# A change to a kernel

A Trainium2 kernel in raw Bass. Each change is traced through the code before it is run; then its result is given, and at the end why.

## The inputs

From the reference program:

~~~python
D_MODEL = 1024
BATCH = 1
SEQ = 512
DEPTH = 1
HGRN_HEADS = 4
HGRN_DK = 128
HGRN_DV = 128
HGRN_WIDTH = HGRN_HEADS * HGRN_DV
HGRN_CHUNK = 64
ATT_HEADS = 8
ATT_DH = 64
ATT_WIDTH = ATT_HEADS * ATT_DH
IDX_HEADS = 8
IDX_DIM = 64
TOPK_MAX = 256
Q_BLOCK = 128
N_BUCKETS = 32
MAX_DISTANCE = 128
MIX_WIDTH = HGRN_WIDTH + ATT_WIDTH
FFN_HIDDEN = -(-8 * D_MODEL // (3 * 256)) * 256
EPS = 1e-6
PROJ_SIZES = (HGRN_HEADS * HGRN_DK,
              HGRN_HEADS * HGRN_DK,
              HGRN_WIDTH,
              HGRN_WIDTH,
              ATT_WIDTH,
              ATT_WIDTH,
              ATT_WIDTH,
              IDX_HEADS * IDX_DIM,
              IDX_DIM,
              IDX_HEADS)
PROJ_TOTAL = sum(PROJ_SIZES)
PROJ_SPLITS = tuple(int(v) for v in np.cumsum(PROJ_SIZES)[:-1])
kernel_name = "hymba_hgrn2_dsa_sandwich_block"
_drawn_inputs = setup_inputs
def setup_inputs(seed: int = 0) -> dict:
    key = jax.random.key(seed)
    ks = jax.random.split(key, 14)
    f32 = jnp.float32
    n = lambda k, shape, s: jax.random.normal(k, shape, f32) * s
    return {
        "x": n(ks[0], (BATCH, SEQ, D_MODEL), 1.0),
        "w_in": n(ks[1], (DEPTH, D_MODEL, PROJ_TOTAL), D_MODEL ** -0.5),
        "lb_logits": n(ks[2], (DEPTH + 1, HGRN_HEADS * HGRN_DK), 0.5),
        "hgrn_gnorm": 1.0 + n(ks[3], (DEPTH, HGRN_DV), 0.1),
        "rel_bias": n(ks[4], (N_BUCKETS, ATT_HEADS), 0.5),
        "w_o": n(ks[5], (DEPTH, MIX_WIDTH, D_MODEL), MIX_WIDTH ** -0.5),
        "norm_pre_mix": 1.0 + n(ks[6], (DEPTH, D_MODEL), 0.1),
        "norm_post_mix": 1.0 + n(ks[7], (DEPTH, D_MODEL), 0.1),
        "norm_pre_ffn": 1.0 + n(ks[8], (DEPTH, D_MODEL), 0.1),
        "norm_post_ffn": 1.0 + n(ks[9], (DEPTH, D_MODEL), 0.1),
        "w_gate": n(ks[10], (DEPTH, D_MODEL, FFN_HIDDEN), D_MODEL ** -0.5),
        "w_up": n(ks[11], (DEPTH, D_MODEL, FFN_HIDDEN), D_MODEL ** -0.5),
        "w_down": n(ks[12], (DEPTH, FFN_HIDDEN, D_MODEL), FFN_HIDDEN ** -0.5),
    }
def setup_inputs(seed=0):
    import zlib
    import numpy as np
    out = dict(_drawn_inputs(seed))
    spreads = {}
    factors = {}
    for name, (base, spread) in spreads.items():
        noise = np.random.default_rng([zlib.crc32(name.encode()), seed]).standard_normal(out[name].shape)
        drawn = base * np.exp(spread * noise) if base else spread * noise
        out[name] = __import__('jax').numpy.asarray(drawn.astype(out[name].dtype))
    for name, factor in factors.items():
        out[name] = (out[name] * factor).astype(out[name].dtype)
    return out
~~~

## The kernel

This version passes the check below. Parts that the changes do not touch are left out, as marked.

~~~python
from contextlib import ExitStack
import numpy as np
import concourse.bass as bass
from concourse import mybir
P = 128
F32 = mybir.dt.float32
F32R = mybir.dt.float32r
U32 = mybir.dt.uint32
ALU = mybir.AluOpType
ACT = mybir.ActivationFunctionType
HEADS_A, DK = 4, 128
HEADS_B, DH = 8, 64
TOPK_MAX = 256
N_BUCKETS, MAX_DISTANCE = 32, 128
EPS = 1e-6
# ... lines 16 to 25 left out
def hymba_layer(nc, x, w_in, lb_logits, hgrn_gnorm, rel_bias, w_o, norm_pre_mix, norm_post_mix,
                norm_pre_ffn, norm_post_ffn, w_gate, w_up, w_down, onehot, out):
    _, S, D = x.shape
    F = w_gate.shape[2]
    TB = S // P
    KT = D // P
    FT = F // P
    W = HEADS_A * DK
    TOP = min(TOPK_MAX, S // 4)
    assert (S, D, W, TB, KT, FT, TOP) == (512, 1024, 512, 4, 8, 22, 128)
# ... lines 36 to 42 left out
    x2_d = nc.dram_tensor("x2_aside", [P, TB * D], F32, kind="Internal").ap()
# ... lines 44 to 50 left out
    for c in range(FT // 2):
        chunks += [("gate", c), ("up", c)]
    J_DN = len(chunks)
    chunks += [("down", c) for c in range(FT // 2)]
# ... lines 55 to 61 left out
    for g, (j, kind, c, m) in enumerate(groups):
# ... lines 63 to 72 left out
    TURN_LAG, PV_LAG = 3, 5
    unit_order = [(0, h) for h in range(HEADS_B - 2)] + [(1, h) for h in range(5)] + [(0, HEADS_B - 2), (0, HEADS_B - 1)]
    unit_order += [(1, h) for h in range(5, HEADS_B)] + [(b, h) for b in range(2, TB) for h in range(HEADS_B)]
    LAST_KEYS = unit_order.index((0, HEADS_B - 2))
    BESIDE = {len(groups) - 2: (4, range(4)), len(groups) - 1: (3, range(4, 9))}
    COPY_FIRST = (LAST_KEYS - 2, LAST_KEYS)
    SB = [j for j in range(J_FF + 4, J_DN)]
    NS = len(SB)
    S_HI = CH + 3 * 512
# ... lines 82 to 92 stand in the diff
        def sem(name):
            return ctx.enter_context(nc.semaphore(name))
        PS = ctx.enter_context(nc.psum_tensor("PS", [P, 8, 512], F32))
        with ExitStack() as low:
            hT_f = low.enter_context(nc.sbuf_tensor("hT_f", [P, 2 * KT * S], F32))
        hT_hi = sb("hT_hi", [P, KT, S], F32R)
        hT_lo = sb("hT_lo", [P, KT, S], F32R)
        with ExitStack() as low:
            W_f = low.enter_context(nc.sbuf_tensor("W_f", [P, 6, CH], F32))
# ... lines 102 to 106 left out
        N1, N2 = FT * 2 * S, 7936
# ... lines 108 to 110 left out
        with ExitStack() as low:
            low.enter_context(nc.sbuf_tensor("A1_front", [P, 6144], F32))
            QK = low.enter_context(nc.sbuf_tensor("QK", [P, 3, HEADS_B, S], F32R))
        with ExitStack() as low:
            low.enter_context(nc.sbuf_tensor("A1_most", [P, 18432], F32))
            w_x = low.enter_context(nc.sbuf_tensor("w_x", [P, 2, CH], F32R))
        ff_lo = sb("ff_lo", [P, FT, S], F32R)
# ... lines 118 to 129 left out
        ss = sb("ss", [P, 40])
        ms = sb("ms", [P, 40])
# ... lines 132 to 177 left out
        mixed, shared = A2[:, 5120:5632], A2[:, 5632:5888]
        fraw = [a1(f * S, S) for f in range(FT)]
        xsum = a1(4096, 2048).rearrange("p (k t) -> p k t", k=KT)
        SC = {1: A2[:, 6144:6400], 2: A2[:, 6400:6784], 3: A2[:, 6784:7296]}
        gain_out = A2[:, 6144:7168]
        raw_ikw = A2[:, 7296:7296 + KT * IKW]
        Bh = A2[:, 0:4096].rearrange("p (h c) -> p h c", h=HEADS_B)
        T_HI = {1: s_t[:, 0, :], 2: s_t[:, 1, :], 3: w_lo[:, 1, 0:1024], 4: A2_r[:, 5888:6912]}
        T_LO = {1: s_t[:, 2, :], 2: s_t[:, 3, :], 3: w_lo[:, 1, 1024:2048], 4: A2_r[:, 6912:7936]}
# ... lines 187 to 193 stand in the diff
        s_x = [sem(f"x_landed{t}") for t in range(TB)]
        s_gin = sem("gain_in_landed")
        s_ones = sem("row_of_ones")
        s_gps0 = sem("gain_in_psum")
        s_small = sem("small_landed")
        s_raw = [sem(f"raw_landed{i}") for i in range(2)]
        s_ikw = sem("ikw_raw_landed")
        s_raw_half = sem("first_w_half_landed")
        s_hi_half = sem("first_w_hi_half")
# ... lines 203 to 209 left out
        s_sqh = sem("square_of_last_half")
        s_ss = sem("sumsq_ready")
        s_rs = sem("rstd_ready")
        s_pool = sem("pool_chain")
        s_dve = sem("dve_chain")
# ... lines 215 to 280 left out
        s_fr = sem("ff_raw_ready")
# ... lines 282 to 302 left out
        s_dsum = sem("down_sums_ready")
        s_dhi = sem("down_hi_ready")
        s_dlo = sem("down_lo_ready")
        s_step = sem("down_step_done")
        s_acc = sem("first_sweep_products")
        s_u = sem("first_sweep_copied")
        s_join = sem("first_sweep_joined")
        s_go = sem("gain_out_landed")
        s_dn = sem("down_psum")
        s_fin = sem("final_ready")
# ... lines 313 to 325 left out
            n = (g - first_group["f"]) * KT - 6
            return range(min(max(n, 0), DOTS), min(max(n + KT, 0), DOTS))
        def level_bank(l, p):
            return 4 + 2 * (l % 2) + p
        def last_of_chunk(g):
            return g + 1 == len(groups) or groups[g + 1][0] != groups[g][0]
        def evacuated(eng, g):
            eng.wait_ge(s_ev[g % 4], g // 4 + 1)
# ... lines 334 to 340 stand in the diff
            n = (unit_order[u][0] + 1) * P
            eng.wait_ge(s_ptp, u + 1)
            if u >= 2:
                eng.wait_ge(s_pv, u - 1)
            copy(PT[u % 2][:, 0:n], PS[:, 2 + u % 2, 0:n]).then_inc(s_pts[u % 2], 1)
        def used(eng, j):
            if j < J_WO:
                eng.wait_ge(s_proj, sum(g[0] <= j for g in groups))
# ... lines 349 to 412 left out
        def kept(c):
            if c < 4:
                rows = hT_f[:, 4096 * (c // 2) + 1024 * (c % 2):4096 * (c // 2) + 1024 * (c % 2 + 1)]
                return rows.rearrange("p (k n) -> p k n", k=2)[:, :, S // 2:S]
            return a1(11264 + S_HI + 512 * (c - 4), 512).rearrange("p (k n) -> p k n", k=2)
        def pieces(t):
            return t.rearrange("p (k n) -> p k n", n=256)
        def down_landed(eng, d):
            eng.wait_ge(s_dw[d % 4], sum(32 if STEPS[e][0] == "one" else 16 for e in range(d % 4, d + 1, 4)))
        def steps_done(eng, n):
            if n == NB:
# ... lines 424 to 429 stand in the diff
            return ring3(n).rearrange("p (k c) -> p k c", k=KT)
        def block_lo(n):
            return ring3_lo(n).rearrange("p (k c) -> p k c", k=KT)
        def block_hi(n):
            return s_w[:, n % 2 * S_HI:n % 2 * S_HI + CH].rearrange("p (k c) -> p k c", k=KT)
        def sums_raw(n):
            return W_f[:, SUMS[n % 2], 0:1536].rearrange("p (i k c) -> p i k c", i=3, k=4)
        def sums_lo_of(n):
# ... lines 438 to 469 left out
        def _(sp):
            for t in range(TB):
                if t == 2:
                    sp.dma_start(raw_view(0)[:, 0:4, :], raw_src(0)[:, 0:4, :]).then_inc(s_raw_half, 16)
                sp.dma_start(xin[:, t, :], x_d[t * P:(t + 1) * P, :]).then_inc(s_x[t], 16)
            sp.dma_start(raw_view(0)[:, 4:8, :], raw_src(0)[:, 4:8, :]).then_inc(s_raw[0], 16)
            sp.dma_start(lbt[:, :, :], lb_logits.rearrange("r (h p) -> p r h", p=P)).then_inc(s_small, 16)
            sp.dma_start(gn[:, :], hgrn_gnorm.rearrange("a p -> p a")).then_inc(s_small, 16)
            sp.dma_start(tab, rel_bias).then_inc(s_small, 16)
            sp.dma_start(oh_sb, onehot).then_inc(s_small, 16)
            sp.dma_start(far[:, :], rel_bias[N_BUCKETS - 1, :].partition_broadcast(P)).then_inc(s_far, 16)
            for j in range(1, J_FF + 4):
                if j == J_IKW:
                    sp.dma_start(raw_view(j), raw_src(j)).then_inc(s_ikw, 16)
                    continue
                if ring_of(j) >= 2:
                    sp.wait_ge(s_lo, j - 2 if j - 2 <= J_IKW else j - 1)
                sp.dma_start(raw_view(j), raw_src(j)).then_inc(s_raw[ring_of(j) % 2], 16)
            for n, j in enumerate(range(J_FF + 4, J_DN)):
                if n < 2:
                    sp.wait_ge(s_lo, j - 1)
                elif n == 2:
                    sp.wait_ge(s_gu, 8)
                else:
                    sp.wait_ge(s_gu2, 2 * (n - 2))
                sp.dma_start(view(ring3(n), j), raw_src(j)).then_inc(s_raw3[n % 3], 16)
            for d, (kind, c) in enumerate(STEPS):
                if d == 0:
                    sp.wait_ge(s_gu2, 2 * (NS - 2))
                elif d < 3:
                    sp.wait_ge(s_prod, 3 * (NS - 2 + d))
                elif d == 3:
                    sp.wait_ge(s_gu2, 2 * NS)
                else:
                    steps_done(sp, d - 3)
                x, y = [wd[(2 * c + k) * P:(2 * c + k + 1) * P, :] for k in range(2)]
                if kind == "one":
                    sp.dma_start(step_raw(d)[:, 0:D], x).then_inc(s_dw[d % 4], 16)
                    sp.dma_start(step_raw(d)[:, D:D + 512], y[:, 512:D]).then_inc(s_dw[d % 4], 16)
                elif kind == "two":
# ... lines 510 to 519 stand in the diff
        def _(pool):
            n_chain = [0]
            def link(ins):
                n_chain[0] += 1
                ins.then_inc(s_pool, 1)
                pool.wait_ge(s_pool, n_chain[0])
            def inv_of(col):
                pool.tensor_tensor(rstd[:, col:col + 1], ms[:, col:col + 1], mhalf[:, 0:1], ALU.pow).then_inc(s_rs, 1)
            def inv_root(col, n, width):
                link(pool.tensor_scalar(ms[:, col:col + n], ss[:, col:col + n], 1.0 / width, EPS, ALU.mult, ALU.add))
                pool.tensor_tensor(rstd[:, col:col + n], ms[:, col:col + n], mhalf[:, 0:n], ALU.pow).then_inc(s_rs, 1)
            link(pool.memset(ident[:, :], 0.0))
            pool.affine_select(out=ident[:, :], in_=ident[:, :], compare_op=ALU.not_equal, fill=1.0, base=0,
                               pattern=[[-1, P]], channel_multiplier=1).then_inc(s_const, 1)
            link(pool.memset(mhalf[:, :], -0.5))
            for t in range(2):
                pool.wait_ge(s_ss, norm("in", t))
# ... lines 537 to 540 left out
            for t in range(2, TB):
                pool.wait_ge(s_ss, norm("in", t))
                inv_of(t)
            link(pool.memset(lmask[:, :, :, :], 1.0))
            for l, z in enumerate(LEVELS):
                for e, (first, step) in enumerate(((0, 1), (P - 1, -1))):
                    v = lmask[:, l, e, :].rearrange("p (n z) -> p n z", z=z)
                    link(pool.affine_select(out=v, in_=v, compare_op=ALU.is_ge, fill=0.0, base=first,
                                            pattern=[[-2 * z, 64 // z], [0, z]], channel_multiplier=step))
                    link(pool.affine_select(out=v, in_=v, compare_op=ALU.is_ge, fill=0.0, base=z - 1 - first,
                                            pattern=[[2 * z, 64 // z], [0, z]], channel_multiplier=-step))
            link(pool.memset(mirror[:, :], 0.0))
            link(pool.affine_select(out=mirror[:, :], in_=mirror[:, :], compare_op=ALU.not_equal, fill=1.0, base=1 - P,
                                    pattern=[[1, P]], channel_multiplier=1))
            link(pool.memset(M0[:, :], 0.0))
# ... lines 556 to 567 left out
            for i, z in enumerate(LEVELS):
                halves = DECAY[z].rearrange("p (n u) -> p n u", u=2)
                pool.tensor_tensor(DECAY[2 * z].unsqueeze(2), halves[:, :, 0:1], halves[:, :, 1:2], ALU.mult).then_inc(s_T, 1)
# ... lines 571 to 585 left out
            for a, gain in enumerate((norm_post_mix, norm_pre_ffn)):
                pool.dma_start(gain_mid[:, a, :], gain[0, :].partition_broadcast(P)).then_inc(s_mid, 16)
            pool.wait_ge(s_ss, norm("hgrn", 0))
            inv_root(16, 16, DK)
            pool.wait_ge(s_rs, norm("hgrn", 0))
# ... lines 591 to 610 left out
            for k in range(TB):
                pool.wait_ge(s_ss, norm("mix", k))
                inv_of(4 + k)
                pool.wait_ge(s_ss, norm("ffn", k))
                inv_of(8 + k)
            pool.wait_ge(s_x2, TB)
            pool.dma_start(x2_d, A2[:, 0:TB * D]).then_inc(s_x2s, 16)
            pool.wait_ge(s_gu2, 2 * NS)
            pool.dma_start(gain_out, norm_post_ffn[0, :].partition_broadcast(P)).then_inc(s_go, 16)
# ... lines 620 to 626 stand in the diff
        def _(act):
            def split(j):
                raw_landed(act, j)
                slot_free(act, j)
                act.activation(w_split(j)[0], raw_view(j), ACT.Copy).then_inc(s_hi, 1)
            def turn_hi(n, banks, t):
                act.wait_ge(s_hps, n + 1)
                act.activation(hT_hi[:, :, t * P:(t + 1) * P],
                               PS[:, banks:banks + 2, :].rearrange("p a (k t) -> p (a k) t", t=P),
                               ACT.Copy).then_inc(s_hhi, 1)
            act.dma_start(gain_row, norm_pre_mix).then_inc(s_gin, 16)
            def square_in(t):
# ... lines 639 to 641 left out
                act.activation(ya[:, 0:D], xin[:, t, :], ACT.Square, accum_out=ss[:, t:t + 1]).then_inc(s_sq, 1)
                act.wait_ge(s_sq, t + 1)
                act.activation(ms[:, t:t + 1], ss[:, t:t + 1], ACT.Copy, scale=1.0 / D, bias=EPS).then_inc(s_ss, 1)
# ... lines 645 to 664 left out
            def evac(g, heads=(0, 1)):
# ... lines 666 to 670 left out
                if kind in ("iq", "aq"):
                    if kind == "aq":
                        act.wait_ge(s_o, TB)
                    for e in range(2):
                        scale = -DH ** -0.5 if kind == "aq" else 1.0
                        act.activation(QS[0:DH, 2 * h + e, :], ps[e * DH:(e + 1) * DH, :], ACT.Copy, scale=scale)
                        act.activation(QX[DH:P, 2 * h + e, :], ps[e * DH:(e + 1) * DH, :], ACT.Copy,
                                       scale=scale).then_inc(s_sth, 1)
# ... lines 679 to 722 left out
            def attend(i):
                if i in COPY_FIRST:
                    turned_to_sbuf(act, i - TURN_LAG, lambda o, p: act.activation(o, p, ACT.Copy))
                if i < UNITS:
# ... lines 727 to 729 left out
                    act.activation(Pb[i % 4][:, 0:n], Pb[i % 4][:, 0:n], ACT.Exp, bias=nm[:, i:i + 1], scale=-1.0,
                                   accum_out=sm[:, b * HEADS_B + h:b * HEADS_B + h + 1]).then_inc(s_ex, 1)
# ... lines 732 to 738 left out
            for g, (j, kind, c, m) in enumerate(groups):
# ... lines 740 to 771 left out
                if g in (G_YNORM + 1, G_YNORM + 2):
                    act.wait_ge(s_rs, norm("hgrn", 0))
                    for i in range(8 * (g - G_YNORM - 1), 8 * (g - G_YNORM)):
                        o = act.activation(ya[:, i * DK:(i + 1) * DK], ya[:, i * DK:(i + 1) * DK], ACT.Copy,
                                           scale=rstd[:, 16 + i:17 + i])
                    o.then_inc(s_yn, 1)
                if g == G_YNORM:
                    act.wait_ge(s_ya, TB)
                    for i in range(16):
# ... lines 781 to 783 left out
                        o = act.activation(junk[:, i % 8 * DK:(i % 8 + 1) * DK], ya[:, i * DK:(i + 1) * DK],
                                           ACT.Square, accum_out=ss[:, 16 + i:17 + i])
                    o.then_inc(s_ss, 1)
# ... lines 787 to 794 left out
            def mean_square(out, src, col):
                if n_squares[0]:
                    act.wait_ge(s_sqm, n_squares[0])
                act.activation(out, src, ACT.Square, accum_out=ss[:, col:col + 1]).then_inc(s_sqm, 1)
                n_squares[0] += 1
                act.wait_ge(s_sqm, n_squares[0])
                act.activation(ms[:, col:col + 1], ss[:, col:col + 1], ACT.Copy, scale=1.0 / D, bias=EPS).then_inc(s_ss, 1)
            def square_mix(k):
                act.wait_ge(s_wo, k + 1)
                mean_square(junk_mid, PS[:, 2 * k:2 * k + 2, :].rearrange("p a n -> p (a n)"), 4 + k)
            def square_x2(k):
                act.wait_ge(s_x2, k + 1)
                mean_square(junk_mid, x2[:, k, :], 8 + k)
# ... lines 808 to 820 left out
            def gate_sigmoid(f, bank):
                act.wait_ge(s_gu, 2 * (f // 2) * 2 + (f % 2) + 1)
                if f >= 2:
                    act.wait_ge(s_fr, f - 1)
# ... lines 825 to 834 left out
            def pass_on(n, step):
                y, z, f = S_BANKS[n % 2]
                to, of, scale = ((PS[:, f, 256:512], PS[:, y, 0:256], -1.0), (PS[:, f, 0:256], PS[:, f, 256:512], 1.0),
                                 (PS[:, z, 0:256], PS[:, f, 256:512], -1.0))[step]
                act.wait_ge(s_prod, 3 * n + step + 1)
                act.activation(to, of, ACT.Copy, scale=scale).then_inc(s_seed, 1)
            def columns_of_step_hi(d):
# ... lines 842 to 844 left out
                else:
                    act.wait_ge(s_dsum, sums_before(d))
# ... lines 847 to 854 left out
                else:
                    steps_done(act, d - 2)
                n = 1536 if kind == "two" else CH
                act.activation(step_hi(d)[:, 0:n], step_raw(d)[:, 0:n], ACT.Copy).then_inc(s_dhi, 1)
            def rows_of_step_hi(d):
# ... lines 860 to 864 left out
                elif d >= 3:
                    steps_done(act, d - 2)
# ... lines 867 to 870 left out
                elif kind == "two":
                    act.wait_ge(s_dsum, sums_before(d))
                    act.activation(rows_hi(d)[:, 0:768], a1(2 * c * S + 256, 768), ACT.Copy).then_inc(s_fhi, 1)
                else:
                    act.wait_ge(s_fr, 2 * c + 2)
# ... lines 876 to 890 left out
            for n in range(NS):
# ... lines 892 to 899 left out
                if n == 1:
                    act.wait_ge(s_fr, 4)
# ... lines 902 to 906 left out
                if n % 2:
                    act.wait_ge(s_cut, n)
                    act.wait_ge(s_gu2, 2 * n)
                    if n > 1:
                        act.wait_ge(s_fr, n + 3)
# ... lines 912 to 914 left out
                if n + 1 < NS:
                    if n:
                        act.wait_ge(s_gu2, 2 * n)
                    last_hi(n + 1)
                act.wait_ge(s_p7, n + 1)
                if n:
                    act.wait_ge(s_cut, n)
                act.activation(shared, PS[:, S_BANKS[n % 2][0], 256:512], ACT.Copy).then_inc(s_p7s, 1)
# ... lines 923 to 929 stand in the diff
                else:
                    columns_of_step_hi(d)
                    rows_of_step_hi(d)
                if d == MID + 1:
                    act.wait_ge(s_acc, 1)
                    for t in range(2):
                        act.activation(first_sum[:, 512 * t:512 * (t + 1)], PS[:, 2 * t, :], ACT.Copy).then_inc(s_u, 1)
# ... lines 937 to 956 stand in the diff
            def link(ins):
                n_chain[0] += 1
                ins.then_inc(s_dve, 1)
                dve.wait_ge(s_dve, n_chain[0])
            def split(j):
                dve.wait_ge(s_hi, j + 1)
                hi, lo = w_split(j)
                dve.tensor_tensor(lo, raw_view(j), hi.bitcast(F32), ALU.subtract).then_inc(s_lo, 1)
# ... lines 965 to 969 left out
            def scale_in(t):
                dve.wait_ge(s_rs, norm("in", t))
                dve.scalar_tensor_tensor(out=xin[:, t, :], in0=xin[:, t, :], scalar=rstd[:, t:t + 1], in1=gain_in,
                                         op0=ALU.mult, op1=ALU.mult).then_inc(s_hx, 1)
# ... lines 974 to 997 left out
            link(dve.tensor_tensor(lbw[:, 0, :], lbt[:, 0, :], lbt[:, 1, :], ALU.max))
# ... lines 999 to 1003 left out
            link(dve.tensor_tensor(lbw[:, 3, :], lbw[:, 1, :], lbw[:, 2, :], ALU.add))
            link(dve.reciprocal(lbw[:, 3, :], lbw[:, 3, :]))
            link(dve.tensor_tensor(lbw[:, 4, :], lbw[:, 1, :], lbw[:, 3, :], ALU.mult))
            link(dve.tensor_scalar(lbw[:, 5, :], lbw[:, 4, :], -1.0, 1.0, ALU.mult, ALU.add))
            def silu_mul(g):
# ... lines 1009 to 1012 left out
                dve.tensor_tensor(dst, PS[:, g % 4, :], dst, ALU.mult).then_inc(s_ev[g % 4], 1)
            def topk_round(r):
# ... lines 1015 to 1017 left out
                link(dve.max(top8[:, :], SC[b]))
                link(dve.match_replace(SC[b], top8[:, :], SC[b], TAKEN))
                if k == 15:
                    dve.tensor_scalar(SC[b], SC[b], 0.5 * (FUTURE + TAKEN), CLOSED, ALU.is_gt,
                                      ALU.mult).then_inc(s_mask, 1)
# ... lines 1023 to 1042 left out
            def later_states():
                dve.wait_ge(s_T, len(LEVELS))
                dve.wait_ge(s_st0, 1)
                for c in range(1, TB - 1):
                    dve.wait_ge(s_kv, c + 1)
                    for h in range(HEADS_A):
                        own = slice(h * P, (h + 1) * P)
                        o = dve.scalar_tensor_tensor(out=St[:, c, own], in0=St[:, c - 1, own], scalar=eB[:, h, c:c + 1],
                                                     in1=PS[:, 4 + c, own], op0=ALU.mult, op1=ALU.add)
# ... lines 1052 to 1061 left out
            def y_gate():
                for h in range(HEADS_A):
                    evacuated(dve, first_group["g"] + h)
                for t in range(TB):
                    dve.wait_ge(s_yt, t + 1)
                    v = gT.rearrange("p (h t) -> p h t", t=S)[:, :, t * P:(t + 1) * P]
                    dve.scalar_tensor_tensor(out=v, in0=PS[:, 4 + t, :].rearrange("p (h t) -> p h t", t=P),
                                             scalar=gn[:, 0:1], in1=v, op0=ALU.mult, op1=ALU.mult).then_inc(s_yg, 1)
            def stack_lo(g, heads=(0, 1)):
# ... lines 1071 to 1074 left out
                scale = -DH ** -0.5 if kind == "aq" else 1.0
                for e in heads[:1] if kind == "ikw" else heads:
# ... lines 1077 to 1083 left out
                    for t in outs[:1] if kind == "aq" else outs:
                        o = dve.scalar_tensor_tensor(out=t, in0=p, scalar=scale, in1=hi, op0=ALU.mult,
# ... lines 1086 to 1095 left out
            def advance(l):
                if l == 0:
                    for h in range(HEADS_A):
                        evacuated(dve, first_group["q"] + h)
                    dve.tensor_tensor(A, qT, bT, ALU.mult).then_inc(s_adv, 1)
# ... lines 1101 to 1108 left out
                dve.tensor_tensor(late_half, late_half, half_before.to_broadcast([P, 1024 // z, z]), ALU.mult)
                for e in range(2):
# ... lines 1111 to 1115 left out
                    o = dve.tensor_tensor(early_half, early_half,
                                          half_after.to_broadcast([P, HEADS_A * TB // 2, 64 // z, z]), ALU.mult)
# ... lines 1118 to 1126 left out
            def y_norm_b(b):
                u = slice(8 * b, 8 * b + 8)
                dve.wait_ge(s_ex, ended(b))
                link(dve.reciprocal(rs[:, u], sm[:, u]))
# ... lines 1131 to 1133 left out
                dve.tensor_tensor(yb[b % 2].rearrange("p (h d) -> p h d", d=DH),
                                  PS[:, 4 + b % 2, :].rearrange("p (h d) -> p h d", d=DH),
                                  rs[:, u].unsqueeze(2).to_broadcast([P, HEADS_B, DH]), ALU.mult).then_inc(s_yb, 1)
# ... lines 1137 to 1155 left out
            for g, (j, kind, _, m) in enumerate(groups):
# ... lines 1157 to 1166 left out
                for u in indexer_beside(g):
                    b, h = u // 8 + 1, u % 8
                    n = (b + 1) * P
                    if u == 0:
                        dve.wait_ge(s_iwp, 1)
                        dve.tensor_scalar(iw[:, :, :], PS[:, 6, 0:TB * HEADS_B].rearrange("p (t h) -> p t h", t=TB),
                                          HEADS_B ** -0.5 * DH ** -0.5, None, ALU.mult).then_inc(s_iws, 1)
                        dve.wait_ge(s_iws, 1)
                    dve.wait_ge(s_rl, u + 1)
                    if h == 0:
                        o = dve.tensor_scalar(SC[b], rl[u % 3][:, 0:n], iw[:, b, h:h + 1], None, ALU.mult)
                    else:
                        dve.wait_ge(s_sc, u)
                        o = dve.scalar_tensor_tensor(out=SC[b], in0=rl[u % 3][:, 0:n], scalar=iw[:, b, h:h + 1],
                                                     in1=SC[b], op0=ALU.mult, op1=ALU.add)
# ... lines 1182 to 1201 left out
                if g == first_group["q"] - 1:
                    for h in range(HEADS_A):
                        evacuated(dve, first_group["f"] + h)
                        o = dve.tensor_scalar(hb(bT, h), hb(kT, h), lbw[:, 5, h:h + 1], lbw[:, 4, h:h + 1],
                                              ALU.mult, ALU.add)
                    link(o)
                    for e in range(2):
                        o = dve.tensor_scalar(chunks_of(kT, e), in_row_order(bT, e), -1.0, 1.0, ALU.mult, ALU.add)
# ... lines 1210 to 1229 left out
            def add_mix(k):
                dve.wait_ge(s_ss, norm("mix", k))
                link(dve.tensor_tensor(scr[k], PS[:, 2 * k:2 * k + 2, :].rearrange("p a n -> p (a n)"),
                                       gain_mid[:, 0, :], ALU.mult))
                dve.wait_ge(s_rs, norm("mix", k))
                dve.scalar_tensor_tensor(out=x2[:, k, :], in0=scr[k], scalar=rstd[:, 4 + k:5 + k],
                                         in1=x2[:, k, :], op0=ALU.mult, op1=ALU.add).then_inc(s_x2, 1)
            def norm_x2(k):
                dve.wait_ge(s_rs, norm("ffn", k))
                dve.wait_ge(s_x2, k + 1)
                dve.scalar_tensor_tensor(out=scr[k], in0=x2[:, k, :], scalar=rstd[:, 8 + k:9 + k],
                                         in1=gain_mid[:, 1, :], op0=ALU.mult, op1=ALU.mult).then_inc(s_hx, 1)
# ... lines 1242 to 1257 left out
            def silu(f, bank):
                dve.wait_ge(s_fs, f + 1)
                dve.tensor_tensor(sig[f % 2], PS[:, bank, :], sig[f % 2], ALU.mult).then_inc(s_si, 1)
                dve.wait_ge(s_si, f + 1)
            def ff_mul(f, bank):
                dve.wait_ge(s_gu, 4 * (f // 2) + 2 + f % 2 + 1)
                dve.tensor_tensor(fraw[f], PS[:, bank, :], sig[f % 2], ALU.mult).then_inc(s_fr, 1)
# ... lines 1265 to 1270 left out
            def row_sums():
                r1, r2, r4 = [tiles_of(T_RAW[i]) for i in (1, 2, 4)]
                dve.wait_ge(s_xs, 1)
                link(dve.tensor_tensor(r1, late_rows(0), early(0), ALU.subtract))
# ... lines 1275 to 1281 left out
            def block_sums(n):
# ... lines 1283 to 1290 left out
                link(dve.tensor_tensor(own[:, 0:2], corner, w[:, 0:4, P:2 * P].unsqueeze(1).to_broadcast([P, 2, 4, P]),
# ... lines 1292 to 1295 left out
            def columns_lo(n, i):
# ... lines 1297 to 1299 left out
                c = slice(i * P, (i + 1) * P)
# ... lines 1301 to 1305 left out
            def cut(n):
                dve.wait_ge(s_gu2, 2 * n + 1)
                dve.wait_ge(s_p7s, n + 1)
                if n and n % 2 == 0:
                    dve.wait_ge(s_fr, n + 4)
# ... lines 1311 to 1313 left out
            def take(n):
                first = results_of(n)[0]
                if n % 2 == 0:
                    dve.wait_ge(s_fs, n + 5)
                    link(dve.tensor_tensor(halves(sig[0]), first, halves(sig[0]), ALU.mult))
                    dve.wait_ge(s_fs, n + 6)
                    dve.tensor_tensor(sig[1], mixed, sig[1], ALU.mult).then_inc(s_free, 1)
                    dve.wait_ge(s_free, n // 2 + 1)
                else:
                    dve.wait_ge(s_gu2, 2 * n + 2)
                    dve.tensor_tensor(halves(fraw[n + 3]), first, halves(sig[0]), ALU.mult).then_inc(s_fr, 1)
                    dve.tensor_tensor(fraw[n + 4], mixed, sig[1], ALU.mult).then_inc(s_fr, 1)
# ... lines 1326 to 1332 stand in the diff
                dve.tensor_tensor(p[:, 1], own[:, 0], p[:, 0], ALU.subtract).then_inc(s_row, 1)
            def step_sums(d):
                kind, c = STEPS[d]
                down_landed(dve, d)
                q = step_raw(d).rearrange("p (q n) -> p q n", q=4)
                if kind == "one":
                    link(dve.tensor_tensor(q[:, 2], q[:, 2], q[:, 1], ALU.add))
                    dve.tensor_tensor(q[:, 1], q[:, 0], q[:, 1], ALU.add)
                    dve.tensor_tensor(q[:, 3], q[:, 2], q[:, 0], ALU.add).then_inc(s_dsum, 1)
                else:
                    p = pair_raw(c)
                    dve.tensor_tensor(pieces(q[:, 2]), kept(c), pieces(q[:, 0]), ALU.add)
                    dve.tensor_tensor(p[:, 1], p[:, 1], p[:, 2], ALU.add).then_inc(s_dsum, 1)
# ... lines 1346 to 1362 left out
            def join_first_sweep():
                one, three = [[x[:, 512 * t:512 * (t + 1)] for t in range(2)] for x in (first_sum, third_sum)]
                dve.wait_ge(s_acc, 2)
                for t in range(2):
                    dve.wait_ge(s_u, t + 1)
                    dve.tensor_tensor(one[t], PS[:, 1 + 2 * t, :], one[t], ALU.add).then_inc(s_join, 1)
                dve.wait_ge(s_acc, 3)
                for t in range(2):
                    dve.wait_ge(s_join, t + 1)
                    dve.tensor_tensor(PS[:, 4 + 2 * t, :], PS[:, 4 + 2 * t, :], one[t], ALU.add).then_inc(s_join, 1)
                dve.wait_ge(s_acc, 4)
                for t in range(2):
                    dve.tensor_tensor(PS[:, 1 + 2 * t, :], PS[:, 5 + 2 * t, :], one[t], ALU.subtract).then_inc(s_join, 1)
                for t in range(2):
                    dve.wait_ge(s_join, 5 + t)
                    dve.wait_ge(s_u, 3 + t)
                    dve.tensor_tensor(PS[:, 5 + 2 * t, :], PS[:, 5 + 2 * t, :], three[t],
                                      ALU.subtract).then_inc(s_join, 1)
# ... lines 1381 to 1398 left out
            for n in range(NS):
# ... lines 1400 to 1402 left out
                    cut(n - 1)
                if n + 1 < NS:
                    columns_lo(n + 1, 0)
                    sums_lo(n + 1)
                else:
                    step_sums(1)
                    columns_of_step_lo(0)
                if n:
# ... lines 1411 to 1417 stand in the diff
                    rows_of_step_lo(0)
            columns_of_step_lo(1)
            rows_of_step_lo(1)
            cut(NS - 1)
            take(NS - 1)
            step_sums(2)
            for d in range(2, MID):
                rows_of_step_lo(d)
# ... lines 1426 to 1431 stand in the diff
            join_first_sweep()
            for d in range(MID + 1, ND):
                if d + 1 < ND and STEPS[d + 1][0] == "two":
                    step_sums(d + 1)
                columns_of_step_lo(d)
# ... lines 1437 to 1453 stand in the diff
                    dve.scalar_tensor_tensor(out=x2[:, t, c], in0=o[:, c], scalar=rstd[:, 12 + t:13 + t],
                                             in1=x2[:, t, c], op0=ALU.mult, op1=ALU.add).then_inc(s_fin, 1)
        @block.tensor
        def _(pe):
            def passes(k, lhs, rhs, out, first, last):
                for n, (a, b) in enumerate(((0, 1), (1, 0), (0, 0))):
                    o = pe.matmul(out, lhs[a], rhs[b], start=(first and n == 0), stop=(last and n == 2))
                return o
# ... lines 1462 to 1585 left out
            for half in range(2):
                o = pe.matmul(PS[:, 2 + half, :], pick_last, gain_in_last[:, half * 512:(half + 1) * 512], start=True, stop=True)
# ... lines 1588 to 1592 left out
            def first_rows(half, m, w, x):
                for k in range(4 * half, 4 * half + 4):
                    pe.matmul(PS[:, m, 0:S // 2], w[:, k, m * P:(m + 1) * P], x[:, k, 0:S // 2],
                              start=(half == 0 and x is hT_hi and w is first_hi and k == 0),
                              stop=(half == 1 and x is hT_lo and k == KT - 1))
# ... lines 1598 to 1691 left out
            def row_block(j, k0, acts, t, first, last, kks=(0, 1)):
                w = w_split(j)
                for kk in kks:
                    k = k0 + kk
                    for half in range(2):
                        o = passes(k, [x[:, t * P:(t + 1) * P] for x in acts(k)],
                                   [x[:, kk, half * 512:(half + 1) * 512] for x in w],
                                   PS[:, 2 * t + half, :], first and kk == 0, last and kk == 1)
# ... lines 1700 to 1745 left out
            for j in range(J_FF, J_FF + 4):
                pe.wait_ge(s_lo, j + 1)
                for m in range(2):
                    if j == J_FF + 2:
                        pe.wait_ge(s_t4, 3)
                    elif j == J_FF + 3:
                        pe.wait_ge(s_fr, m + 1)
                    feature_group(w_split(j), m, P, GATE_UP_BANKS[j][m], S // 2 if j < J_FF + 2 else 0, S, s_gu)
            def block_product(n, i, fresh=False):
# ... lines 1755 to 1760 left out
                else:
                    k0, c = {1: (0, slice(0, P)), 2: (4, slice(0, P)), 3: (0, slice(P, 2 * P)), 4: (4, slice(P, 2 * P))}[i]
# ... lines 1763 to 1769 left out
                for k in range(4):
                    for p, (a, b) in enumerate(((0, 1), (1, 0), (0, 0))):
# ... lines 1772 to 1775 left out
            for n in range(NS):
# ... lines 1777 to 1779 left out
                elif n >= 2:
                    pe.wait_ge(s_fr, n + 2)
# ... lines 1782 to 1794 left out
            def step_product(d, i, start=False, tiles=(0, 1)):
                kind, c = STEPS[d]
                if kind == "one":
                    row, col = {1: (2, 0), 5: (0, 1), 6: (3, 3), 7: (1, 2)}[i]
                    lo = (pieces(row_sums_of(A2_r, c))[:, row] if row < 2 else pieces(rows_lo(d))[:, row - 2])
                else:
                    row, col = {2: (1, 0), 3: (0, 1), 4: (2, 2)}[i]
                    lo = pieces(pair_lo(c))[:, 1 + row]
                hi = pieces(rows_hi(d))[:, row]
                w = [x[:, 512 * col:512 * (col + 1)] for x in (step_hi(d), step_lo(d))]
                bank = {1: 0, 2: 0, 3: 1, 4: 4, 5: 5, 6: 1, 7: 4}[i]
                for t in tiles:
                    for p, (a, b) in enumerate(((0, 1), (1, 0), (0, 0))):
                        o = pe.matmul(PS[:, bank + 2 * t, :], (hi, lo)[a][:, t * P:(t + 1) * P], w[b],
                                      start=(start and p == 0), stop=(p == 2), skip_group_check=True)
                return o
            def step_rows(d, t, ks=(0, 1), some=(0, 1)):
                c = STEPS[d][1]
                w = [view(x, J_DN + c) for x in (step_hi(d), step_lo(d))]
                x = [x.rearrange("p (f n) -> p f n", f=2) for x in (rows_hi(d), pair_lo(c))]
                for k in ks:
                    for half in some:
                        for p, (a, b) in enumerate(((0, 1), (1, 0), (0, 0))):
                            o = pe.matmul(PS[:, 2 * t + half, :], x[a][:, k, t * P:(t + 1) * P],
                                          w[b][:, k, half * 512:(half + 1) * 512], start=False,
                                          stop=(p == 2), skip_group_check=True)
                return o
            def step_ready(d):
                pe.wait_ge(s_dlo, d + 1)
                pe.wait_ge(s_flo, d + 1)
            step_ready(0)
            pe.wait_ge(s_free, NS // 2)
            step_product(0, 7, True)
# ... lines 1828 to 1831 left out
            step_product(0, 5, True)
            step_product(0, 1, True, (0,))
            pe.wait_ge(s_fr, FT - 1)
            step_product(0, 1, True, (1,))
            step_product(0, 6, True).then_inc(s_step, 1)
            for d in range(1, NB - 1):
                step_ready(d)
                for i in (7, 5, 1, 6):
                    o = step_product(d, i)
                o.then_inc(s_step, 1)
            step_ready(NB - 1)
            for i in (1, 6, 7, 5):
                step_product(NB - 1, i).then_inc(s_acc, 1)
            step_ready(MID)
            for half, wait, n in ((0, s_u, 0), (1, s_join, 4)):
                for t in range(TB):
# ... lines 1848 to 1869 stand in the diff
        'norm_pre_ffn', 'norm_post_ffn', 'w_gate', 'w_up', 'w_down']
_OUTS = [((1, 512, 1024), 'float32')]
def kernel(**inputs):
    import numpy as _np
    import concourse.bacc as _bacc
    from concourse import mybir as _mybir
    from concourse.bass_utils import run_bass_kernel_spmd as _run
    nc = _bacc.Bacc("TRN2", target_bir_lowering=False, num_devices=1)
# ... lines 1878 to 1886 left out
    for i, (shape, dtype) in enumerate(_OUTS):
# ... lines 1888 to 1893 left out
~~~

## The check

Each version is built for the chip and then run in the instruction-level simulator with its race detector on. The run must end, and the outputs must be finite and agree with the reference within bounds. A version can fail by a data race, a semaphore race, a deadlock, NaN or inf, wrong values, a read of memory that it has not written, or a refusal by the build. The simulator fills memory that was never written with NaN and refuses most reads of bytes that still belong to an earlier tile.

## Change 1, to the kernel above

~~~diff
--- before.py
+++ after.py
@@ -82,11 +82,14 @@
     S_BANKS = ((4, 5, 6), (1, 2, 3))
     Y_A_AT = {23 + 2 * h: h for h in range(HEADS_A)}
     TURN_BANK = (4, 6, 4, 2)
-    NB = 8
+    NB = 10
     STEPS = [("one", c) for c in range(NB)] + [("all", NB)] + [("two", c) for c in range(NB)]
     STEPS += [("all", c) for c in range(NB + 1, FT // 2)]
     ND = len(STEPS)
     MID = NB
+    LAST = (2, 3, 0, 1)
+    HALVES = [(2, 1), (3, 1), (2, 0), (3, 0), (0, 0), (0, 1), (1, 0), (1, 1)]
+    OPENING = (0, 1, 4, 6)
     with ExitStack() as ctx:
         def sb(name, shape, dt=F32):
             return ctx.enter_context(nc.sbuf_tensor(name, shape, dt))
@@ -187,7 +190,7 @@
         T_RAW = {1: a1(20480, 1024), 2: a1(21504, 1024), 3: a1(2048, 1024), 4: A2[:, 6912:7936]}
         RING = (0, 1, 4)
         SUMS = (3, 2)
-        fin = hT_f[:, 0:4 * D].rearrange("p (s n) -> p s n", s=2)
+        squares, fin = hT_f[:, 0:4 * D], hT_f[:, 4 * D:8 * D].rearrange("p (t n) -> p t n", t=TB)
         first_sum, third_sum = hT_f[:, 6144:7168], hT_f[:, 7168:8192]
         junk = a1(18432, 1024)
         junk_mid = a1(10240, 1024)
@@ -334,7 +337,7 @@
         NORMS = [("in", t) for t in range(TB)] + [("hgrn", 0)]
         for t in range(TB):
             NORMS += [("mix", t), ("ffn", t)]
-        NORMS += [("out", t) for t in range(TB)]
+        NORMS += [("out", t) for t in LAST]
         def norm(kind, t):
             return NORMS.index((kind, t)) + 1
         def turned_to_sbuf(eng, u, copy):
@@ -424,6 +427,8 @@
                 eng.wait_ge(s_acc, 4)
             else:
                 eng.wait_ge(s_step, n - (n > NB))
+        def squared(i):
+            return i + 1 + sum(n < i for n in OPENING)
         def sums_before(d):
             return sum(STEPS[e][0] != "all" for e in range(d + 1))
         def block_raw(n):
@@ -510,10 +515,10 @@
                     sp.dma_start(step_raw(d)[:, 0:D], y).then_inc(s_dw[d % 4], 16)
                 else:
                     sp.dma_start(view(step_raw(d), J_DN + c), raw_src(J_DN + c)).then_inc(s_dw[d % 4], 16)
-            for t in range(TB):
+            for i, t in enumerate(LAST):
                 for half in range(2):
                     c = slice(half * 512, (half + 1) * 512)
-                    sp.wait_ge(s_fin, 2 * t + half + 1)
+                    sp.wait_ge(s_fin, 2 * i + half + 1)
                     sp.dma_start(out_d[t * P:(t + 1) * P, c], x2[:, t, c]).then_inc(s_out, 16)
             sp.wait_ge(s_out, 16 * 2 * TB)
         @block.gpsimd
@@ -620,7 +625,7 @@
             pool.wait_ge(s_x2s, 16)
             steps_done(pool, NB)
             pool.dma_start(A2[:, 0:TB * D], x2_d).then_inc(s_x2r, 16)
-            for t in range(TB):
+            for t in LAST:
                 pool.wait_ge(s_ss, norm("out", t))
                 inv_of(12 + t)
         @block.scalar
@@ -923,7 +928,23 @@
             columns_of_step_hi(1)
             pass_on(NS - 1, 2)
             rows_of_step_hi(1)
+            def square_half(i):
+                t, half = HALVES[i]
+                b = 2 * t + half
+                act.activation(squares[:, b * 512:(b + 1) * 512], PS[:, b, :], ACT.Square,
+                               accum_out=ss[:, 32 + b:33 + b]).then_inc(s_sqh, 1)
+                act.wait_ge(s_sqh, squared(i))
+                if i in OPENING:
+                    act.activation(ms[:, 32 + t:33 + t], ss[:, 32 + b:33 + b], ACT.Copy, scale=1.0 / D,
+                                   bias=EPS).then_inc(s_sqh, 1)
+                else:
+                    act.activation(ms[:, 12 + t:13 + t], ss[:, 32 + b:33 + b], ACT.Identity, scale=1.0 / D,
+                                   bias=ms[:, 32 + t:33 + t]).then_inc(s_ss, 1)
             for d in range(2, ND):
+                if d == ND - 1:
+                    steps_done(act, MID + 1)
+                    square_half(0)
+                    square_half(1)
                 if d <= MID:
                     rows_of_step_hi(d)
                     columns_of_step_hi(d)
@@ -937,20 +958,9 @@
                     for t in range(2):
                         act.wait_ge(s_join, 3 + t)
                         act.activation(third_sum[:, 512 * t:512 * (t + 1)], PS[:, 4 + 2 * t, :], ACT.Copy).then_inc(s_u, 1)
-            for t in range(TB - 1):
-                act.wait_ge(s_dn, t + 1)
-                mean_square(fin[:, t % 2, 0:D], PS[:, 2 * t:2 * t + 2, :].rearrange("p a n -> p (a n)"), 12 + t)
-            t = TB - 1
-            for half in range(2):
-                act.wait_ge(s_dn, t + half + 1)
-                act.activation(fin[:, t % 2, half * 512:(half + 1) * 512], PS[:, 2 * t + half, :], ACT.Square,
-                               accum_out=ss[:, 32 + half:33 + half]).then_inc(s_sqh, 1)
-                act.wait_ge(s_sqh, 2 * half + 1)
-                if half == 0:
-                    act.activation(ms[:, 32:33], ss[:, 32:33], ACT.Copy, scale=1.0 / D, bias=EPS).then_inc(s_sqh, 1)
-                else:
-                    act.activation(ms[:, 12 + t:13 + t], ss[:, 33:34], ACT.Identity, scale=1.0 / D,
-                                   bias=ms[:, 32:33]).then_inc(s_ss, 1)
+            for i in range(2, len(HALVES)):
+                act.wait_ge(s_dn, i - 1)
+                square_half(i)
         @block.vector
         def _(dve):
             n_chain = [0]
@@ -1326,7 +1336,7 @@
             def ff_row_sums(c):
                 if c == 0:
                     dve.wait_ge(s_x2s, 16)
-                dve.wait_ge(s_fr, 2 * c + 2)
+                dve.wait_ge(s_fr, FT if c >= 8 else 2 * c + 2)
                 p = pair_raw(c)
                 own = pieces(row_sums_of(A2, c))
                 link(dve.tensor_tensor(own, p[:, 0:2][:, ::-1], p[:, 1:4:2][:, ::-1], ALU.subtract))
@@ -1411,7 +1421,7 @@
                     take(n - 1)
                 if n + 1 < NS:
                     columns_lo(n + 1, 1)
-                if n % 2 == 0 and n // 2 < NB:
+                if n % 2 == 0 and n // 2 < 8:
                     ff_row_sums(n // 2)
                 if n + 2 == NS:
                     step_sums(0)
@@ -1426,6 +1436,8 @@
                 if d + 1 < MID:
                     step_sums(d + 1)
                 columns_of_step_lo(d)
+                if d in (4, 6):
+                    ff_row_sums(6 + d // 2)
             rows_of_step_lo(MID)
             columns_of_step_lo(MID)
             step_sums(MID + 1)
@@ -1437,17 +1449,15 @@
                 rows_of_step_lo(d)
             dve.wait_ge(s_x2r, 16)
             dve.wait_ge(s_go, 16)
-            for t in range(TB):
-                o = fin[:, t % 2, D:2 * D]
-                if t < TB - 1:
-                    dve.wait_ge(s_ss, norm("out", t))
-                    link(dve.tensor_tensor(o, PS[:, 2 * t:2 * t + 2, :].rearrange("p a n -> p (a n)"), gain_out,
-                                           ALU.mult))
-                else:
-                    for half in range(2):
-                        c = slice(half * 512, (half + 1) * 512)
-                        dve.wait_ge(s_sqh, 2 * half + 1)
-                        link(dve.tensor_tensor(o[:, c], PS[:, 2 * t + half, :], gain_out[:, c], ALU.mult))
+            dve.wait_ge(s_join, 8)
+            dve.wait_ge(s_dsum, sums_before(ND - 1))
+            for i, (t, half) in enumerate(HALVES):
+                o = fin[:, t, :]
+                c = slice(half * 512, (half + 1) * 512)
+                dve.wait_ge(s_sqh, squared(i))
+                link(dve.tensor_tensor(o[:, c], PS[:, 2 * t + half, :], gain_out[:, c], ALU.mult))
+                if i in OPENING:
+                    continue
                 dve.wait_ge(s_rs, norm("out", t))
                 for half in range(2):
                     c = slice(half * 512, (half + 1) * 512)
@@ -1848,22 +1858,23 @@
                     pe.wait_ge(wait, n + t + 1)
                     o = step_rows(MID, t, (0, 1), (half,))
             o.then_inc(s_step, 1)
-            for d in range(MID + 1, MID + 1 + NB):
+            for d in range(MID + 1, ND - 3):
                 step_ready(d)
                 for i in (2, 4, 3):
                     o = step_product(d, i)
                 o.then_inc(s_step, 1)
-            step_ready(ND - 2)
-            for t in range(2):
-                step_rows(ND - 2, t)
+            for d in (ND - 3, ND - 2):
+                step_ready(d)
+                step_product(d, 4)
+            for d in (ND - 3, ND - 2):
+                step_product(d, 2, tiles=(0,))
             step_ready(ND - 1)
             for t in range(2):
-                step_rows(ND - 1, t).then_inc(s_dn, 1)
-            step_rows(ND - 2, 2)
-            step_rows(ND - 1, 2).then_inc(s_dn, 1)
-            for half in range(2):
-                for d in (ND - 2, ND - 1):
-                    o = step_rows(d, TB - 1, (0, 1), (half,))
+                step_product(ND - 1, 4, tiles=(t,)).then_inc(s_dn, 1)
+            step_product(ND - 1, 2, tiles=(0,)).then_inc(s_dn, 1)
+            for i, t in ((3, 0), (2, 1), (3, 1)):
+                for d in range(ND - 3, ND):
+                    o = step_product(d, i, tiles=(t,))
                 o.then_inc(s_dn, 1)
     return nc
 _INS = ['x', 'w_in', 'lb_logits', 'hgrn_gnorm', 'rel_bias', 'w_o', 'norm_pre_mix', 'norm_post_mix',
~~~

### Trace

1. Hunks in order.
- `NB` goes from 8 to 10; new `LAST`, `HALVES`, `OPENING`. This alters `STEPS`, `ND`, `MID`, `kept(c)` and the counts on `s_step`, `s_dw`, `s_dsum`.
- `squares` = `hT_f` floats 0:4096; `fin` = floats 4096:8192 as four tiles.
- `NORMS` "out" entries follow `LAST` (`s_ss`, `s_rs`).
- `squared(i)`: target values for `s_sqh`.
- SP output loop follows `LAST` (`s_fin`).
- Pool `inv_of(12 + t)` follows `LAST`.
- ACT `square_half`: PSUM bank `2t+half`, `squares`, `ss[32:40]`, `ms[32:36]`, `ms[12:16]`; halves 0 and 1 are issued at `d == ND - 1`.
- ACT tail: halves 2..7 behind `s_dn`.
- `ff_row_sums` waits `s_fr >= FT` for c ≥ 8; the n loop is capped at 8; c = 8, 9 are issued at d = 4, 6.
- DVE tail follows `HALVES`, with new waits on `s_join` and `s_dsum`.
- PE tail: steps 18..20 are reordered, six `s_dn` increments.

2. Steps. `STEPS` is "one" at d = 0..9, "all" at d = 10, "two" at d = 11..20; `range(11, 11)` is empty. ND = 21, MID = 10. The gate/up chunks number 22 and `SB` starts at `J_FF + 4`, so NS = 18. `kept(9)` ends at 11264 + S_HI + 3072; the definition of `CH` and the size of that region are left out.

3. Which banks are final after the "all" step? In `step_product`, i = 2 writes banks 0, 2; i = 3 banks 1, 3; i = 4 banks 4, 6. Banks 5 and 7 get no "two" product. `HALVES[0] = (2, 1)` is bank 5 and `HALVES[1] = (3, 1)` is bank 7, so both are final after `step_rows(MID, ...)`.

4. Does the early square wait for the right step? `steps_done(act, 11)`: n > NB, so it waits `s_step >= 10`. Steps 0..8 give 9, step 9 increments `s_acc` only, step 10 gives the tenth, on its last matmul. The Trainium skill, "PSUM — Partial Sum Buffer", states that matmuls start and complete in program order, so that increment covers banks 5 and 7. The DVE's join writes to them precede those matmuls through `pe.wait_ge(s_join, 4 + t + 1)`. Later PE writes go to banks 0..4 and 6 only, so no collision arises.

5. Is `s_step` still sufficient? The PE loop `range(11, 18)` brings it to 17. SP at d = 20 waits `steps_done(17)`, value 16. ACT at d = 20 waits `steps_done(18)`, value 17, which is reached. The old code had the same shape: ND = 19, final count 16, wait `steps_done(17 - 1)` = 15, and at d = 18 the same value. With the new maximum 17 ≥ 17 no wait starves. `step_ready(20)` needs ACT and DVE work that depends on step 17 only, and steps 18, 19 are not required.

6. `s_dn` against `HALVES`. PE increments: 1 bank 4, 2 bank 6, 3 bank 0, then (3,0) bank 1 gives 4, (2,1) bank 2 gives 5, (3,1) bank 3 gives 6. ACT i = 2..7 waits `s_dn >= i - 1` and reads banks 4, 6, 0, 1, 2, 3. Each matches. Each bank has all of d = 18, 19, 20 before its increment: product 4 on both tiles, product 2 tile 0, then the three triples.

7. `s_sqh` counts. i = 0: square 1, opening 2. i = 1: 3, 4. i = 2: 5. i = 3: 6. i = 4: 7, 8. i = 5: 9. i = 6: 10, 11. i = 7: 12. `squared` gives 1, 3, 5, 6, 7, 9, 10, 12, which agrees. The bias `ms[:, 32 + t]` is covered: i = 2 waits 5 ≥ 2, i = 5 waits 9 ≥ 8, i = 7 waits 12 ≥ 11. One in-order queue increments it. Closing halves give `s_ss` in order t = 2, 3, 0, 1, which is `LAST`; pool, `s_rs` and `s_fin` follow. DVE reads a bank only after `squared(i)`, so after ACT's read of it. Columns 32..39 fit `[P, 40]`.

8. Who else uses `squares`? `hT_f` has 8192 floats. `kept(0)` is rows 0:1024, columns 256:512 and 768:1024. `kept(1)`: 1280:1536, 1792:2048. `kept(2)`: within 4096:5120. `kept(3)`: within 5120:6144. Bank 5 writes floats 2560:3072, bank 7 3584:4096: clear of every `kept`. Banks 0..3 write 0:2048 over `kept(0)`, `kept(1)`, read by DVE in `step_sums(11)`, `step_sums(12)`. ACT's `columns_of_step_hi(20)` waits `s_dsum >= sums_before(20)` = 20 first, which orders those reads. `low` closes before `hT_hi` and `hT_lo` are allocated, so they alias these bytes; their PE readers finished before `s_gu2` and `s_step`.

9. Who else uses `fin`? `fin[:, 2]` is 6144:7168, `first_sum`; `fin[:, 3]` is 7168:8192, `third_sum`; `fin[:, 0:2]` covers `kept(2)`, `kept(3)`. The DVE's reads of these are in `join_first_sweep` and `step_sums`. The new `dve.wait_ge(s_join, 8)` (2+2+2+2 increments) and `dve.wait_ge(s_dsum, 20)` (20 non-"all" steps) order them. ACT's writes of both sums were waited through `s_u`.

10. First DVE tail trips. i = 0 writes `fin[2]` 512:1024 and continues; i = 1 `fin[3]` 512:1024; i = 2 writes `fin[2]` 0:512, and `link` completes both halves before the `scalar_tensor_tensor` reads. The inner loop rebinds `half` and `c`, and both are reset on the next trip.

11. `ff_row_sums` timing. In the n loop, even n = 0..14 give c = 0..7, as with NB = 8. c = 8 is issued at d = 4 and c = 9 at d = 6, ahead of `rows_of_step_lo(8)` and `(9)`. `take(17)` has already issued the `s_fr` increments up to `fraw[21]`, total 22 = FT, on the same queue, so the wait is met. It writes `row_sums_of(A2, c)` for c = 8, 9. At 512 floats per c, c = 0..7 would fill 0:4096 and c = 8, 9 would take 4096:5120, below `mixed` at 5120. The definition of `row_sums_of`, the `s_row` waits and the writer of `kept(c)` are left out and cannot be checked.

12. x2 restore. Pool reloads `A2[:, 0:4096]` after `steps_done(pool, 10)`, `s_acc >= 4`, the end of step 9, after all PE reads of row sums. ACT's and DVE's reads precede `step_ready(9)`.

13. Ring reuse at the tail. Steps 18, 19, 20 are now live together on PE. `step_hi(20)` and `rows_hi(20)` are written after step 17, which needs three slots; the `d - 2` wait (steps up to d − 3 done) fits a ring of three. The old tail read steps 17 and 18 together. The ring definitions and the DVE lo-side waits are left out.

14. Operands. `ACT.Identity` with a pointer bias, a one-bank PSUM input and `accum_out` are all legal on ScalarE; DVE takes one PSUM input. No allocation changes.

15. Weighing. The printed lines show no certain fault. The riskiest new access is the DVE write of `fin` over `first_sum`, `third_sum` and `kept`, closed by `dve.wait_ge(s_join, 8)` and `dve.wait_ge(s_dsum, sums_before(ND - 1))`. The remaining risk is `kept(8)`, `kept(9)` and the new row sums overlapping another buffer in unprinted lines with nothing ordering the accesses, which would show as a data race. The forecast is a pass.

Verdict before the run: it passes the check (chance of passing: 62 in 100).

### Result

The version passed the check. It also gave the right result on a Trainium2 chip.

## Why change 1 passed

A near version failed with a data race:

~~~text
PsumBankConflict: PSUM bank conflict (core 0): DVE READ(PS) and the earlier Activation READ(PS) both use PSUM bank 5, partitions 0-31, and nothing orders them: the earlier instruction is Activation instruction #480 and engine DVE is only synchronized with Activation instructions through #479.
Prior Instruction I-1519 : ACT Activation wait:S[down_step_done]>=10 out=[dt.float32@hT_f_set+2560:[[8192, 128], [1, 512]], dt.float32@ss_set+33:[[40, 128], [1, 1]]] in=[dt.float32@PS_set+2560:[[4096, 128], [1, 512]], 0, 1, 0] func=ActivationFunctionType.Square  update:S[square_of_last_half]++1
[cut]
~~~

From that version to this one (the hunks that bear on the fault; 4 others are left out):

~~~diff
--- before.py
+++ after.py
@@ -88,4 +88,7 @@
     ND = len(STEPS)
     MID = NB
+    LAST = (2, 3, 0, 1)
+    HALVES = [(2, 1), (3, 1), (2, 0), (3, 0), (0, 0), (0, 1), (1, 0), (1, 1)]
+    OPENING = (0, 1, 4, 6)
     with ExitStack() as ctx:
         def sb(name, shape, dt=F32):
@@ -425,4 +428,6 @@
             else:
                 eng.wait_ge(s_step, n - (n > NB))
+        def squared(i):
+            return i + 1 + sum(n < i for n in OPENING)
         def sums_before(d):
             return sum(STEPS[e][0] != "all" for e in range(d + 1))
@@ -924,5 +929,21 @@
             pass_on(NS - 1, 2)
             rows_of_step_hi(1)
+            def square_half(i):
+                t, half = HALVES[i]
+                b = 2 * t + half
+                act.activation(squares[:, b * 512:(b + 1) * 512], PS[:, b, :], ACT.Square,
+                               accum_out=ss[:, 32 + b:33 + b]).then_inc(s_sqh, 1)
+                act.wait_ge(s_sqh, squared(i))
+                if i in OPENING:
+                    act.activation(ms[:, 32 + t:33 + t], ss[:, 32 + b:33 + b], ACT.Copy, scale=1.0 / D,
+                                   bias=EPS).then_inc(s_sqh, 1)
+                else:
+                    act.activation(ms[:, 12 + t:13 + t], ss[:, 32 + b:33 + b], ACT.Identity, scale=1.0 / D,
+                                   bias=ms[:, 32 + t:33 + t]).then_inc(s_ss, 1)
             for d in range(2, ND):
+                if d == ND - 1:
+                    steps_done(act, MID + 1)
+                    square_half(0)
+                    square_half(1)
                 if d <= MID:
                     rows_of_step_hi(d)
@@ -938,22 +959,7 @@
                         act.wait_ge(s_join, 3 + t)
                         act.activation(third_sum[:, 512 * t:512 * (t + 1)], PS[:, 4 + 2 * t, :], ACT.Copy).then_inc(s_u, 1)
-            def square_half(t, half, n):
-                col = 2 * t + half
-                act.activation(squares[:, col * 512:(col + 1) * 512], PS[:, col, :], ACT.Square,
-                               accum_out=ss[:, 28 + col:29 + col]).then_inc(s_sqh, 1)
-                act.wait_ge(s_sqh, n)
-            steps_done(act, MID + 1)
-            for t in (2, 3):
-                square_half(t, 1, 2 * t - 3)
-                act.activation(ms[:, 30 + t:31 + t], ss[:, 29 + 2 * t:30 + 2 * t], ACT.Copy, scale=1.0 / D,
-                               bias=EPS).then_inc(s_sqh, 1)
-            for t in range(2):
-                act.wait_ge(s_dn, t + 1)
-                mean_square(squares[:, t * D:(t + 1) * D], PS[:, 2 * t:2 * t + 2, :].rearrange("p a n -> p (a n)"), 12 + t)
-            for t in (2, 3):
-                act.wait_ge(s_dn, t + 1)
-                square_half(t, 0, t + 3)
-                act.activation(ms[:, 12 + t:13 + t], ss[:, 28 + 2 * t:29 + 2 * t], ACT.Identity, scale=1.0 / D,
-                               bias=ms[:, 30 + t:31 + t]).then_inc(s_ss, 1)
+            for i in range(2, len(HALVES)):
+                act.wait_ge(s_dn, i - 1)
+                square_half(i)
         @block.vector
         def _(dve):
@@ -1444,17 +1450,13 @@
             dve.wait_ge(s_x2r, 16)
             dve.wait_ge(s_go, 16)
-            steps_done(dve, MID + 1)
             dve.wait_ge(s_join, 8)
             dve.wait_ge(s_dsum, sums_before(ND - 1))
-            for t in (2, 3):
-                link(dve.tensor_tensor(fin[:, t, 512:D], PS[:, 2 * t + 1, :], gain_out[:, 512:D], ALU.mult))
-            for t in range(TB):
+            for i, (t, half) in enumerate(HALVES):
                 o = fin[:, t, :]
-                dve.wait_ge(s_dn, t + 1)
-                if t < 2:
-                    link(dve.tensor_tensor(o, PS[:, 2 * t:2 * t + 2, :].rearrange("p a n -> p (a n)"), gain_out,
-                                           ALU.mult))
-                else:
-                    link(dve.tensor_tensor(o[:, 0:512], PS[:, 2 * t, :], gain_out[:, 0:512], ALU.mult))
+                c = slice(half * 512, (half + 1) * 512)
+                dve.wait_ge(s_sqh, squared(i))
+                link(dve.tensor_tensor(o[:, c], PS[:, 2 * t + half, :], gain_out[:, c], ALU.mult))
+                if i in OPENING:
+                    continue
                 dve.wait_ge(s_rs, norm("out", t))
                 for half in range(2):
~~~

The tightest place is the tail, where ScalarE (`square_half`) and VectorE (the product with `gain_out`) both read each PSUM bank. The rule is in the Trainium skill, "PSUM — Partial Sum Buffer": two engines on one bank and quadrant at once collide, reads against reads included. The message applies the same rule.

The line that keeps it right is `dve.wait_ge(s_sqh, squared(i))`. The values 1, 3, 5, 6, 7, 9, 10, 12 are the counts of `s_sqh` after the Square of banks 5, 7, 4, 6, 0, 1, 2, 3. VectorE therefore enters a bank after ScalarE's single read of it, which itself follows the PE through `steps_done(act, MID + 1)` or `s_dn`.

In the near version both engines waited for the PE, `s_step >= 10`, and not for each other. I-1519 is `square_half(2, 1, 1)`: it waits `down_step_done >= 10`, reads PS at 2560 (bank 5), and writes `hT_f` at 2560 and `ss` column 28 + 5 = 33. The VectorE instruction is cut from the message; it is likely `dve.tensor_tensor(fin[:, t, 512:D], PS[:, 2 * t + 1, :], ...)` at t = 2, behind `steps_done(dve, MID + 1)`, `s_join` and `s_dsum`, none of which follows that Square. The near version on a chip: not run.

The trace in hindsight. Step 7 decided it: it recounted `squared` and stated "DVE reads a bank only after `squared(i)`". Step 5 is wrong in its aside on the old code: `steps_done(16)`, value 15, is ScalarE's wait at d = 18 alone (d = 17 waits for 14), and it lay one below the final count 16, whereas the new wait of 17 equals the new final count, so the shape is not the same. Its counts for the new code are right.

Step 15 ranked the write of `fin` as riskiest, but the near version had both `s_join` and `s_dsum` waits and failed on the `s_sqh` ordering.

Resting on left-out lines or a guess: step 2 (NS = 18, the region of `kept(9)`), step 5 (VectorE waits behind `step_ready(20)`), step 8 (the branch condition above the `s_dsum` wait in `columns_of_step_hi`), step 11 (512 floats per c), step 12 (readers of the row sums) and step 13 (ring of three). The simulator run reported no race for `kept(8)`, `kept(9)`, the row sums or the ring, and the chip run gave right values.

To carry over. When a tail is reordered so that ScalarE and VectorE both read a finished PSUM bank, check bank by bank that one waits on the other's read, with the semaphore counts worked out. A wait by each on the matmul alone leaves the two reads unordered.
